# A change to a kernel

A Trainium2 kernel in raw Bass. Each change is traced through the code before it is run; then its result is given, and at the end why.

## The inputs

From the reference program:

~~~python
D_MODEL = 1024
BATCH = 1
SEQ = 512
DEPTH = 2
GRID_W = 64
CTX_LEN = 256
N_EVEN = (DEPTH + 1) // 2
N_ODD = DEPTH // 2
MLA_HEADS = 8
MLA_Q_RANK = 384
MLA_KV_RANK = 256
MLA_NOPE = 64
MLA_ROPE = 32
MLA_V = 64
MLA_QK = MLA_NOPE + MLA_ROPE
GQA_HEADS = 8
GQA_KV_HEADS = 2
GQA_DIM = 64
EVEN_SPLITS = (MLA_Q_RANK, MLA_KV_RANK, MLA_ROPE, GQA_HEADS * GQA_DIM,
               GQA_KV_HEADS * GQA_DIM, GQA_KV_HEADS * GQA_DIM)
EVEN_IN = sum(EVEN_SPLITS)
EVEN_MIX = MLA_HEADS * MLA_V + GQA_HEADS * GQA_DIM
MLSTM_HEADS = 8
MLSTM_QK = 64
MLSTM_V = 128
MLSTM_CONV = 3
MLSTM_CHUNK = 64
ODD_SPLITS = (2 * MLSTM_HEADS * MLSTM_QK, MLSTM_HEADS * MLSTM_V, MLSTM_HEADS * MLSTM_V, 4 * MLSTM_HEADS)
ODD_IN = sum(ODD_SPLITS)
D_FF = 2816
FFN_CONV = 3
Q_BLOCK = 128
ROPE_THETA = 10000.0
EPS = 1e-6
DEPTH_2 = 1
CHUNK = 64
HEAD_DIM = 64
A_HEADS = 4
A_LEFT_CHUNKS = 8
A_BAND = (A_LEFT_CHUNKS + 1) * CHUNK
REL_CLIP = 128
B_HEADS = 4
IDX_HEADS = 4
IDX_DIM = 64
TOPK_MAX = 256
def setup_inputs(seed=0):
    out = dict(first_inputs(seed))
    for name, value in second_inputs(seed + 1).items():
        if name != "x":
            out[name + "_2"] = value
    return out
def setup_inputs(seed=0):
    import zlib
    import numpy as np
    out = dict(_drawn_inputs(seed))
    spreads = {}
    factors = {'norm1_g': 3.468,
     'ffn_conv_b': 6.473,
     'mla_qa_g': 8.0,
     'mla_kva_g': 8.0,
     'mla_q_g': 8.0,
     'mla_k_g': 8.0,
     'gqa_q_g': 8.0,
     'gqa_k_g': 8.0,
     'ml_conv_b': 6.783,
     'ml_out_g': 4.331,
     'g_mix_2': 3.97,
     'qk_gain_a_2': 8.0,
     'rel_bias_2': 8.0,
     'qk_gain_b_2': 8.0,
     'g_idx_k_2': 7.298,
     'conv_b_2': 3.386,
     'lru_ba_2': 36.422,
     'lru_bx_2': 25.45,
     'b_gate_2': 22.596,
     'g_ffn_2': 4.125}
    for name, (base, spread) in spreads.items():
        noise = np.random.default_rng([zlib.crc32(name.encode()), seed]).standard_normal(out[name].shape)
        drawn = base * np.exp(spread * noise) if base else spread * noise
        out[name] = __import__('jax').numpy.asarray(drawn.astype(out[name].dtype))
    for name, factor in factors.items():
        out[name] = (out[name] * factor).astype(out[name].dtype)
    return out
~~~

## The kernel

This version passes the check below. Parts that the changes do not touch are left out, as marked.

~~~python
from contextlib import ExitStack, contextmanager
import numpy as np
import concourse.bass as bass
from concourse import mybir
F32 = mybir.dt.float32
F32R = mybir.dt.float32r
BF16 = mybir.dt.bfloat16
ALU = mybir.AluOpType
ACT = mybir.ActivationFunctionType
AX = mybir.AxisListType
P = 128
D, KD = 1024, 8
LAT, CTX = 512, 256
ALL = LAT + CTX
# ... lines 15 to 35 left out
class Count:
    def __init__(self, sem):
        self.sem, self.base = sem, 0
class Chain:
    def __init__(self, engine, count):
        self.engine, self.count, self.n, self.turn = engine, count, 0, None
    def step(self, instruction):
        instruction.then_inc(self.count.sem, 1)
        self.n += 1
    def sync(self):
        if self.turn is None:
            self.engine.wait_ge(self.count.sem, self.count.base + self.n)
        else:
            i, per = self.turn
            self.engine.wait_ge(self.count.sem, i * per + (self.count.base + self.n))
# ... lines 51 to 82 left out
class Kernel:
    def __init__(self, nc, arrays, stack):
        self.nc, self.d, self.temps = nc, arrays, 0
        sem = lambda name: Count(stack.enter_context(nc.semaphore(name)))
        self.sb = lambda name, shape: stack.enter_context(nc.sbuf_tensor(name, shape, F32))
# ... lines 88 to 92 left out
        for name, count, floats in weight_plan():
# ... lines 94 to 107 left out
        for chunk, (name, _, _) in enumerate(self.chunks):
# ... lines 109 to 129 left out
        self.pe_a = sem("pe_a")
# ... lines 131 to 160 left out
        self.tail_lat = sem("tail_lat")
        self.raw_lat = sem("raw_lat")
# ... lines 163 to 169 stand in the diff
        self.last_rooted = sem("last_rooted")
        self.last_normed = sem("last_normed")
        self.last_turned = sem("last_turned")
        self.last_put = sem("last_put")
# ... lines 174 to 194 left out
        self.psum = stack.enter_context(nc.psum_tensor("pair", [P, 4096], F32))
        self.pairs = [self.psum[:, 1024 * i:1024 * i + 1024] for i in range(4)]
        self.xT = self.sb("xT", [P, KD, ALL])
        self.vec = self.sb("vec", [P, NVEC])
        self.ident = self.sb("ident", [P, P])
        self.ones = self.sb("ones", [P, P])
# ... lines 201 to 203 left out
        self.rinv = self.sb("rinv", [P, ALL])
        self.rcol = self.sb("rcol", [P, ALL // P])
        self.eps = self.sb("eps", [P, 1])
        self.root = self.sb("root", [P, 1])
# ... lines 208 to 210 left out
    def temp(self, name, shape, dtype=F32):
        if self.space is not None and dtype == F32 and \
                self.space_at + int(np.prod(shape[1:])) <= self.space.shape[1]:
            return self.carve(shape)
        self.temps += 1
        return self.nc.sbuf_tensor(f"{name}_{self.temps}", shape, dtype)
# ... lines 217 to 242 left out
    def begin_split(self, names, ahead=True):
        first, (start, count, _) = self.first(names[0]), self.plan[names[-1]]
# ... lines 245 to 253 left out
    def split_high(self, act, chunk, i=0):
# ... lines 255 to 260 left out
        self.nc.scalar.activation(self.w_high[:, n % 2, 0:floats], self.ring[:, chunk % RING, 0:floats],
                                  ACT.Copy).then_inc(self.high_ready.sem, 1)
    def split_half(self, engine, chunk, half):
# ... lines 264 to 266 left out
        to, of = self.w_high[:, n % 2, at], self.ring[:, chunk % RING, at]
# ... lines 268 to 292 left out
    def feature_products(self, chunk, block, cols=256):
# ... lines 294 to 302 left out
    def product(self, pe, out, chunk, kt, cols, block, high, low, tokens, i=0, on_tile=None, lat_done=None):
# ... lines 304 to 322 left out
    def opening(self, pe, jobs, norm):
        cols = lambda chunk: self.chunks[chunk][2] // KD
# ... lines 325 to 340 left out
        for out, chunk, block, rows, done in jobs:
# ... lines 342 to 349 left out
        for _ in range(n):
# ... lines 351 to 354 left out
    def v(self, name, k=0, n=1, rows=P):
        at, _ = VEC[name]
        return self.vec[0:rows, at + k:at + k + n]
# ... lines 358 to 371 left out
        n0, count, _ = self.plan[names[-1]]
# ... lines 373 to 393 left out
def ring_turns(eng, count, body, last_differs=False, start=0):
# ... lines 395 to 407 left out
    summed, turned = K.pe_b, K.pe_c
# ... lines 409 to 414 left out
    bank = lambda c: K.psum[:, 512 * (0, 1, 2, 3, 5)[c % 5]:512 * (0, 1, 2, 3, 5)[c % 5] + 256]
# ... lines 416 to 422 left out
            sp.dma_start(K.xT[:, 0:4, :], K.d["xT"][:, 0:4, :]).then_inc(K.tokens_loaded[0].sem, 16)
            K.send(sp, 2)
            sp.dma_start(K.xT[:, 4:8, :], K.d["xT"][:, 4:8, :]).then_inc(K.tokens_loaded[1].sem, 16)
            K.send(sp, 3)
            sp.dma_start(K.ident[:], K.d["ident"]).then_inc(K.constants_loaded.sem, 16)
# ... lines 428 to 517 left out
    def __init__(self, K, tokens, gain, scale, shift, y, inverted=False):
        self.K, self.parts, self.gain, self.scale, self.shift, self.y = K, spans(tokens), gain, scale, shift, y
        self.tokens = tokens
        self.idle = 8 if inverted else 6
        self.inverted, self.late_context = inverted, not inverted and tokens > LAT
        self.halves = 1
        self.scaled, self.high_done, self.low_done = K.norm_scaled, K.norm_high, K.norm_low
        self.steps = [(j, a, b, k) for j, (a, b) in enumerate(self.parts) for k in range(KD)]
# ... lines 526 to 530 left out
        K = self.K
# ... lines 532 to 540 left out
    def pool(self, pool):
        K = self.K
        pool.wait_ge(K.coef_ready.sem, K.coef_ready.base + 1)
        K.split_half(K.nc.gpsimd, self.first + 1, 0).then_inc(K.half_ready.sem, 1)
        K.split_half(K.nc.gpsimd, self.first + 1, 1).then_inc(K.pool_half.sem, 1)
        pool.wait_ge(K.high_ready.sem, K.split_number[self.first] + 1)
        pool.wait_ge(K.pool_half.sem, K.pool_half.base + 1)
        pool.sem_inc(K.high_ready.sem, 1)
    def act(self, act):
        K = self.K
# ... lines 551 to 567 left out
        K, nc = self.K, self.K.nc
# ... lines 569 to 607 left out
    def end(self):
        for c in (self.scaled, self.high_done, self.low_done):
            c.base += len(self.steps)
        self.K.half_ready.base += self.halves
        self.K.pool_half.base += 1
        self.K.coef_ready.base += 1
        for c in (self.K.ctx_inverted, self.K.ctx_spread, self.K.ctx_copied):
            c.base += self.late_context
def project_stage(K, names, tokens, blocks, store, norm=None):
# ... lines 617 to 623 left out
        def _(sp):
            K.stream(sp, names)
        @block.tensor
        def _(pe):
            if norm:
                K.opening(pe, [(K.pairs[b], first + b // 2, b % 2, P, filled) for b in range(4)], norm)
            for b in range(blocks):
                if b >= 4:
                    pe.wait_ge(free[b % 4].sem, free[b % 4].base + b // 4)
                if norm and b < 4:
                    continue
                K.product(pe, K.pairs[b % 4], first + b // 2, KD, 256, b % 2, K.h_high, K.h_low,
                          tokens).then_inc(filled.sem, 1)
# ... lines 637 to 672 left out
    def __init__(self, K, rows, junk, at, count, scale=1.0):
        self.scale = scale
        self.K, self.rows, self.junk, self.at, self.count = K, rows, junk, at, count
        self.silu_done = K.act_e
# ... lines 677 to 679 left out
    def act(self, act):
        act.wait_ge(self.K.rows_loaded.sem, self.K.rows_loaded.base + 32)
        for n in range(2):
            op = self.K.nc.scalar.activation(self.rows[n], self.rows[n], ACT.Silu)
        op.then_inc(self.silu_done.sem, 1)
    def sum(self, dve, chain, m, chunk):
        K, nc = self.K, self.K.nc
# ... lines 687 to 703 left out
        K, nc = self.K, self.K.nc
# ... lines 705 to 709 left out
    def end(self):
        self.K.rows_loaded.base += 32
        self.silu_done.base += 1
class Modulation:
    def __init__(self, K, c_rows, junk, sums):
        self.K, self.c_rows, self.junk, self.sums = K, c_rows, junk, sums
        self.silu_done = K.act_e
    def send(self, sp):
        sp.dma_start(self.c_rows[:], self.K.d["c_rows"]).then_inc(self.K.loaded.sem, 16)
    def act(self, act):
        act.wait_ge(self.K.loaded.sem, self.K.loaded.base + 16)
        self.K.nc.scalar.activation(self.c_rows[:], self.c_rows[:], ACT.Silu).then_inc(self.silu_done.sem, 1)
    def chunk(self, dve, g):
        K, nc = self.K, self.K.nc
        chain = Chain(dve, K.dve_chain)
        _, c, _ = K.chunks[g]
# ... lines 726 to 739 left out
        K, nc = self.K, self.K.nc
# ... lines 741 to 747 left out
    def __init__(self, K, sq, tokens, gather, spare):
        self.spare = spare[:, 768:]
        self.K, self.sq, self.tokens, self.gather = K, sq, tokens, gather
        self.pieces = spans(tokens) if tokens > LAT else [(0, CTX), (CTX, LAT)]
        self.squared, self.added, self.summed = K.sq_squared, K.sq_added, K.sq_summed
        self.rooted, self.inverted, self.tail_done = K.sq_rooted, K.sq_inverted, K.tail_lat
        self.columns = (K.psum[:, 3072:3076], K.psum[:, 3584:3586])
    def add_columns(self, a, e, buffer, start, stop):
        K = self.K
# ... lines 757 to 770 left out
        K, nc = self.K, self.K.nc
# ... lines 772 to 784 left out
        K, nc = self.K, self.K.nc
# ... lines 786 to 801 left out
        K, nc = self.K, self.K.nc
        before = 0 if self.gather else KD - 1
# ... lines 804 to 807 left out
    def dve(self, dve, k):
        if self.gather and 1 <= k <= KD - 2:
            dve.wait_ge(self.squared.sem, self.squared.base + k + 1)
            if k > 1:
                dve.wait_ge(self.added.sem, self.added.base + k - 1)
            self.K.nc.vector.tensor_tensor(self.sq[:, 0, 0:self.tokens], self.sq[:, 0, 0:self.tokens],
                                           self.sq[:, 1, 0:self.tokens], ALU.add).then_inc(self.added.sem, 1)
    def dve_end(self, dve):
        K = self.K
        dve.wait_ge(self.rooted.sem, self.rooted.base + 1)
        K.nc.vector.reciprocal(K.rcol[:, 0:4], K.rcol[:, 0:4]).then_inc(self.inverted.sem, 1)
    def end(self):
        self.squared.base += KD + 1
        self.added.base += (KD - 2) * self.gather
        self.summed.base += 2 + (KD - 1) * (not self.gather)
        self.rooted.base += 1 + (self.tokens > LAT)
        self.inverted.base += 1
        self.tail_done.base += 1
class Down:
    def __init__(self, K, name, high, low, kt, tokens, gate, stats, sq, hidden, lows):
        self.K, self.name, self.high, self.low, self.kt, self.tokens = K, name, high, low, kt, tokens
        self.gate, self.stats, self.sq, self.hidden, self.lows = gate, stats, sq, hidden, lows
        self.first, self.per = K.first(name), down_blocks(kt)
        self.parts, self.pairs = spans(tokens), 3 if stats else 4
        self.filled, self.product_lat, self.taken = K.pe_c, K.pe_e, K.dve_e
        self.split_tail = stats and tokens > LAT
        self.out = lambda b: K.pairs[(b + 2 * (kt % 2)) % self.pairs if not stats or kt % 2 == 0 else (b + 2) % 3]
        self.squares = Squares(K, sq, tokens, True, self.out(KD - 2)) if stats else None
# ... lines 836 to 838 left out
        K, nc = self.K, self.K.nc
# ... lines 840 to 854 left out
    def act(self, act):
        K, nc = self.K, self.K.nc
        if self.stats:
            nc.scalar.activation(K.root[:], K.eps[:], ACT.Sqrt)
        for c in range(KD // self.per):
            act.wait_ge(self.filled.sem, self.filled.base + c * self.per)
            K.split_high(act, self.first + c + 1)
            for k in range(c * self.per, (c + 1) * self.per) if self.stats else ():
                self.squares.act(act, k, (self.taken.sem, self.taken.base + k + 1))
        if self.stats:
            self.squares.act_end(act)
    def add_left(self, dve):
        K, nc, b = self.K, self.K.nc, KD - 1
# ... lines 868 to 878 left out
        K, nc = self.K, self.K.nc
# ... lines 880 to 906 left out
    def end(self):
        self.filled.base += KD
        self.taken.base += KD
        if self.stats:
            self.squares.end()
            self.product_lat.base += self.split_tail
def ffn_stage(K, layer, part, tokens, high, low, out_gate, norm=None, beside=None, left=None, late=None):
# ... lines 914 to 919 left out
    K.begin_split([name, down_name], ahead=not last)
# ... lines 921 to 939 left out
        block = stack.enter_context(nc.Block())
# ... lines 941 to 969 left out
        def _(pool):
            if norm:
                norm.pool(pool)
# ... lines 973 to 1099 left out
def residual_split_stage(K, name, high, low, kt, per, tokens, gate, raw=None, ahead=True, stats=True,
                         reload=False, beside=None, split=0, highs=0, order=None, last=None):
# ... lines 1102 to 1109 left out
    start, count, _ = K.plan[name]
    own = [g for g in range(start, start + count) if K.chunks[g][0] == name] + [start + count]
    other = [g for g in range(start, start + count) if K.chunks[g][0] != name]
# ... lines 1113 to 1118 left out
        def _(sp):
            if reload:
                sp.dma_start(K.xT[:], K.d["xT"]).then_inc(K.loaded.sem, 16)
            if beside is not None:
                sp.wait_ge(low_ready.sem, low_ready.base + 4)
                beside.send(sp)
            K.stream(sp, [name])
# ... lines 1126 to 1204 left out
            def _(pool):
                half = order[0] // (kt // 2)
                K.split_half(nc.gpsimd, first, half).then_inc(K.half_ready.sem, 1)
                K.split_half(nc.gpsimd, first, 1 - half).then_inc(K.high_ready.sem, 1)
# ... lines 1209 to 1275 left out
def ffn(K, layer, tokens, gate, gain, scale=None, shift=None):
# ... lines 1277 to 1296 left out
def heads_stage(K, names, tiles, tokens, tables, rot, norm):
# ... lines 1298 to 1314 left out
    with ExitStack() as stack:
        sb = lambda name, shape: stack.enter_context(K.temp(name, shape))
# ... lines 1317 to 1321 left out
        block = stack.enter_context(nc.Block())
        @block.sync
        def _(sp):
            sp.dma_start(trig[:], K.d[tables]).then_inc(K.loaded.sem, 16)
            sp.dma_start(rotm[:], K.d[rot]).then_inc(K.loaded.sem, 16)
            K.stream(sp, names)
# ... lines 1328 to 1372 left out
        def _(act):
            norm.act(act)
            def root(j):
# ... lines 1376 to 1379 left out
                nc.scalar.activation(std[0:r, j % 2, :], stat[0:r, 0:tokens], ACT.Sqrt,
                                     bias=K.eps[0:r], scale=t["scale"]).then_inc(std_ready.sem, 1)
# ... lines 1382 to 1406 left out
        def _(dve):
# ... lines 1408 to 1412 left out
            def normalise(j):
# ... lines 1414 to 1421 left out
                to = y1[0:r, j % 3, 0:tokens] if t["rope"] else t["dst"]
                nc.vector.tensor_tensor(to, y0[0:r, j % 2, 0:tokens], factor, ALU.mult).then_inc(normed.sem, 1)
# ... lines 1424 to 1463 left out
    if norm:
        norm.end()
    K.loaded.base += 32
    raw_done.base += n
    normed.base += n - 1
    for c in (stat_done, sq_ready, std_ready, gained):
# ... lines 1470 to 1476 stand in the diff
    K.begin_split(names, ahead)
    with nc.Block() as block:
        @block.sync
        def _(sp):
            K.stream(sp, names)
        @block.tensor
        def _(pe):
            for j, (chunk, last, mms, cols, dst) in enumerate(jobs):
# ... lines 1485 to 1488 left out
                for m, (lhs, rhs) in enumerate(mms):
                    mm = nc.tensor.matmul(K.pairs[j % 4][:, 0:cols], lhs, rhs, start=m == 0, stop=m == len(mms) - 1)
# ... lines 1491 to 1494 left out
        def source(j):
            ps = K.pairs[j % 4][:, 0:jobs[j][3]]
            shape = jobs[j][4].shape
# ... lines 1498 to 1503 stand in the diff
            for j in range(len(jobs)):
# ... lines 1505 to 1514 stand in the diff
                nc.vector.memset(ones, 1.0)
            K.split_fresh_low(dve)
# ... lines 1517 to 1526 stand in the diff
UNITS = 16
STEPS = 7
PEAKS = 7
def attend_stage(K, qT, kT, gqT, gkT, val, mixT, ident_r, c_high, c_low, row_lat, top, parts):
    nc = K.nc
    scored, probed, rowed, weighted = K.pe_a, K.pe_b, K.pe_c, K.pe_d
# ... lines 1533 to 1541 left out
    other = lambda u: slice(64 - 64 * (u % 2), P - 64 * (u % 2))
# ... lines 1543 to 1545 left out
    keys = lambda u: gkT[data(u), u // 4, :] if gqa(u) else kT[:, u - 8, :]
# ... lines 1547 to 1550 left out
    staged, so_far = {}, 0
    for kind, u in order:
        so_far += 1 if kind == doubled else 1 + new_keys(u)
        staged[kind, u] = so_far
# ... lines 1555 to 1558 left out
        pair = 4 + u // 4 if gqa(u) else (u - 8) // 2
# ... lines 1560 to 1564 left out
    scores = lambda g: K.psum[:, 1536 + 512 * (g % 2):2048 + 512 * (g % 2)]
# ... lines 1566 to 1568 left out
    with ExitStack() as stack:
# ... lines 1570 to 1580 left out
        block = stack.enter_context(nc.Block())
        @block.sync
        def _(sp):
            beside.send(sp)
            K.stream(sp, ["w_ada0r"])
        @block.tensor
        def _(pe):
            def peak_piece(u, n):
                b, r = u % 2, slice(0, P) if gqa(u) else slice(0, 96)
                if n == 0:
                    if gqa(u):
                        pe.wait_ge(lows.sem, lows.base + u + 1)
                    else:
                        pe.wait_ge(highs.sem, highs.base + staged[plain, u])
                if PEAKS * (u - 1) + n >= 3:
                    pe.wait_ge(maxed.sem, maxed.base + PEAKS * u + n - 2)
                if n < 3:
                    first = (4, 0, 2)[n]
                    jobs = [(first, 0, LAT, ALL), (first + 1, CTX, LAT, ALL)]
                else:
                    jobs = [(n - 3, 0, 0, LAT)]
# ... lines 1602 to 1604 left out
                mm.then_inc(scored.sem, 1)
# ... lines 1606 to 1611 left out
            def score_step(u, s):
                g, b, r = STEPS * u + s, u % 2, slice(0, 97)
                if s == 0 and u > 0:
                    pe.wait_ge(row_ready.sem, row_ready.base + u + 1)
                    pe.wait_ge(lows.sem, lows.base + u + 1)
                    if gqa(u):
                        pe.wait_ge(highs.sem, highs.base + staged[doubled, u])
                if g >= 2:
                    pe.wait_ge(exped.sem, exped.base + g - 1)
                jobs = [(s, 0, LAT, 0)] if s < 6 else [(4, LAT, ALL, 0), (5, LAT, ALL, CTX)]
                for c, a, e, at in jobs:
                    to, ks = scores(g)[:, at:at + e - a], slice(c * P, c * P + P)
# ... lines 1624 to 1662 left out
        def _(act):
            def stage_stacked(u):
                if new_keys(u):
                    nc.scalar.activation(k_high[:, key_buffer(u), :], gkT[:, u // 4, :], ACT.Copy).then_inc(highs.sem, 1)
                nc.scalar.activation(q_high[data(u), u % 2, :], query(u), ACT.Copy).then_inc(highs.sem, 1)
# ... lines 1668 to 1679 left out
            def place_row(u):
                act.wait_ge(rowed.sem, rowed.base + u + 1)
                to = q_low if gqa(u) else q_high
# ... lines 1683 to 1853 left out
    def __init__(self, K, inv, mixT):
        self.K, self.inv, self.mixT = K, inv, mixT
        self.lat, self.ctx = K.psum[:, 3072:3584], K.psum[:, 3840:4096]
        self.rows, self.sums, self.tile = slice(64, P), slice(0, 64), 3
        self.weighted = K.pe_d.base
        self.scaled = K.last_scaled
    def pe(self, pe, n):
        pass
    def act(self, act, n):
        if n == KD - 1:
            act.wait_ge(self.scaled.sem, self.scaled.base + 2)
# ... lines 1865 to 1881 left out
    def end(self):
        self.scaled.base += 2
# ... lines 1884 to 1887 left out
    raw_done, summed, spread = K.pe_a, K.pe_b, K.pe_c
# ... lines 1889 to 1906 left out
        block = stack.enter_context(nc.Block())
        @block.sync
        def _(sp):
            sp.dma_start(trig[:], K.d["trig_gqa"]).then_inc(K.loaded.sem, 16)
            sp.dma_start(rotm[:], K.d["rot_gqa"]).then_inc(K.loaded.sem, 16)
            sp.dma_start(sel, K.d["sel2"]).then_inc(K.loaded.sem, 16)
            sp.dma_start(back[:], K.d["back"]).then_inc(K.loaded.sem, 16)
            K.stream(sp, ["w_att_in"])
# ... lines 1915 to 2057 left out
    raw_done, summed, spread, valued = K.pe_a, K.pe_b, K.pe_c, K.pe_d
# ... lines 2059 to 2081 left out
        block = stack.enter_context(nc.Block())
        @block.sync
        def _(sp):
            sp.dma_start(trig, K.d["trig_mla"]).then_inc(K.loaded.sem, 16)
            sp.dma_start(rotm[:], K.d["rot_mla"]).then_inc(K.loaded.sem, 16)
            sp.dma_start(sel, K.d["sel"]).then_inc(K.loaded.sem, 16)
            K.stream(sp, ["w_q", "w_kn", "w_va"])
# ... lines 2089 to 2343 left out
def mix0(K):
    nc = K.nc
    with ExitStack() as outer:
        sb = lambda name, shape: outer.enter_context(K.temp(name, shape))
        ident_r = outer.enter_context(nc.sbuf_tensor("ident_r", [P, P], F32R))
        c_high, c_low = (outer.enter_context(nc.sbuf_tensor(n, [P, 5, ALL], F32R)) for n in ("c_high", "c_low"))
        low = sb("low", [P, KD, ALL])
# ... lines 2351 to 2364 left out
        with K.split_weights():
# ... lines 2366 to 2368 left out
            with K.activations(ALL), K.temp("inv", [P, ALL]) as inv:
                residual_split_stage(K, "w_att_out", K.h_high, K.h_low, KD, 2, ALL, 2, raw=lambda k: low[:, k, :],
                                     ahead=False, reload=True, beside=beside, order=[4, 5, 6, 7, 0, 1, 2, 3],
# ... lines 2372 to 2375 left out
QK_ORDER = [4, 5, 6, 7, 0, 1, 2, 3]
def gate_conv_stage(K, qT, kT, keysT, floorT, top, norm):
# ... lines 2378 to 2385 left out
    R = 64
    gates, turns = K.pairs[3], K.pairs[3]
# ... lines 2388 to 2390 left out
    with ExitStack() as stack:
        sb = lambda name, shape: stack.enter_context(K.temp(name, shape))
        gi, gx, soft, run = (sb(n, [R, ALL]) for n in ("gi", "gx", "soft", "run"))
        zero, high = sb("zero", [R, ALL]), sb("high", [R, ALL])
        buf = sb("buf", [P, 2, ALL])
        block = stack.enter_context(nc.Block())
        @block.sync
        def _(sp):
            K.stream(sp, ["w_ml_gate"])
            K.stream(sp, ["w_ml_qk"])
# ... lines 2401 to 2421 left out
        def _(act):
# ... lines 2423 to 2444 left out
            nc.scalar.activation(soft[:], soft[:], ACT.Ln, bias=K.ones[0:R, 0:1]).then_inc(soft_ready.sem, 1)
# ... lines 2446 to 2452 left out
            nc.scalar.activation(soft[:, 0:LAT], gx[:, 0:LAT], ACT.Exp, scale=-1.0).then_inc(floor_ready.sem, 1)
            chain.close()
        @block.gpsimd
        def _(pool):
            norm.pool(pool)
        @block.vector
        def _(dve):
# ... lines 2460 to 2463 left out
            def conv(p):
                dve.wait_ge(tap.sem, tap.base + p + 1)
                b, ps = QK_ORDER[p], product_of(p)
# ... lines 2467 to 2505 left out
            nc.vector.tensor_tensor(gi[:], gi[:], run[:], ALU.subtract).then_inc(keys_ready.sem, 1)
# ... lines 2507 to 2517 left out
            nc.vector.tensor_tensor(gx[:, 0:LAT], high[:, 0:LAT], run[:, 0:LAT], ALU.add).then_inc(tops_ready.sem, 1)
# ... lines 2519 to 2523 left out
            nc.vector.tensor_copy(floorT[:].rearrange("p t c -> p (t c)"), turns[:, 512:512 + 4 * R])
            chain.close()
    norm.end()
    for c, n in ((done, 8), (tap, 8), (silu, 8), (conved, 8), (gate_done, 1), (turned, 2), (soft_ready, 1),
                 (floor_ready, 1), (gate_read, 1), (keys_ready, 1), (tops_ready, 1)):
        c.base += n
# ... lines 2530 to 2536 stand in the diff
    mixed, den_ready, added, normed, diag_ready = K.dve_a, K.dve_b, K.dve_c, K.dve_d, K.dve_e
    out_ready, staged = K.tail_lat, K.pool_a
# ... lines 2539 to 2543 left out
    scores = lambda g: K.psum[:, 512 * (g % 2):512 * (g % 2) + 512]
    tops = lambda d, a, e: K.psum[:, 1024 + 512 * d + a:1024 + 512 * d + e]
    sums = lambda d, t: (2048 + 512 * d + 129 * t) if t < 3 else (3072 + 129 * d)
    turns = K.psum[:, 3584:4096]
    hs = lambda t: K.xT[:, t // 2, LAT + P * (t % 2):LAT + P * (t % 2) + P]
    with ExitStack() as stack:
        sb = lambda name, shape: stack.enter_context(K.temp(name, shape))
        half = lambda name, shape: stack.enter_context(K.temp(name, shape, F32R))
        kS, qS, qL = half("kS", [P, 2, ALL]), half("qS", [P, 2, LAT]), half("qL", [P, 2, LAT])
        own = lambda h: slice(64 * (h % 2), 64 * (h % 2) + 64)
        other = lambda h: own(h + 1)
        prob = sb("prob", [P, 2, 2, 6 * LAT])
        hn, junk = heads_of(K), sb("junk", [P, P])
# ... lines 2557 to 2563 stand in the diff
        @block.sync
        def _(sp):
            sp.dma_start(causal[:], K.d["causal"]).then_inc(K.loaded.sem, 16)
        @block.gpsimd
        def _(pool):
# ... lines 2569 to 2583 stand in the diff
                    pool.wait_ge(scored.sem, scored.base + JOBS * (h - 1))
                chain.step(nc.gpsimd.tensor_copy(qS[r, b, :], qT[r, h // 2, :]))
                chain.step(nc.gpsimd.tensor_copy(kS[r, b, :], kT[r, h // 2, :]))
                nc.gpsimd.tensor_copy(qS[o, b, :], qT[r, h // 2, :])
                chain.sync()
                for to in (r, o):
                    nc.gpsimd.tensor_tensor(qL[to, b, :], qT[r, h // 2, :], qS[r, b, :].bitcast(F32), ALU.subtract)
                nc.gpsimd.tensor_tensor(kS[o, b, :], kT[r, h // 2, :], kS[r, b, :].bitcast(F32),
                                        ALU.subtract).then_inc(staged.sem, 1)
                if h >= 3:
                    root(h - 3)
            root(HEADS - 3)
            root(HEADS - 2)
            chain.close()
# ... lines 2598 to 2606 stand in the diff
                    mm = nc.tensor.matmul(tops(d, 0, LAT), both[:, row:row + 1].broadcast_to([P, P]), top[:],
                                          start=True, stop=True)
# ... lines 2609 to 2624 stand in the diff
                    pe.wait_ge(mixed.sem, mixed.base + JOBS * h + JOBS)
                if h > 0:
# ... lines 2627 to 2630 left out
                for d, t in GROUPS[n]:
                    keys = [4, 5] + (list(range(t + 1)) if d == 0 else list(range(t, 4)))
# ... lines 2633 to 2635 left out
                if n in (0, 3, 4):
                    mm.then_inc(summed.sem, 1)
            def turn(h):
                pe.wait_ge(normed.sem, normed.base + h + 1)
                if h > 0:
                    pe.wait_ge(out_ready.sem, out_ready.base + h)
# ... lines 2642 to 2645 left out
            for h in range(HEADS + 1):
# ... lines 2647 to 2650 left out
                if h == HEADS:
                    pe.wait_ge(out_ready.sem, out_ready.base + h - 2)
# ... lines 2653 to 2674 left out
        @block.scalar
        def _(act):
# ... lines 2677 to 2683 stand in the diff
                        col = 32 * d + h
                        op = nc.scalar.activation(weight(h, d, s, lo, hi), tops(d, lo, hi), ACT.Exp,
# ... lines 2686 to 2691 stand in the diff
                for t in range(4):
                    nc.scalar.activation(hs(t), K.psum[:, sums(0, t):sums(0, t) + P], ACT.Identity,
                                         scale=den[:, 0, t:t + 1]).then_inc(first_read.sem, 1)
            def square(h):
                chain = Chain(act, K.act_chain)
                for t in range(4):
# ... lines 2698 to 2700 left out
                    op = nc.scalar.activation(junk[:], hs(t), ACT.Square, accum_out=squares[:, t:t + 1])
                    if t < 3:
# ... lines 2703 to 2710 stand in the diff
                    read_first(h - 1)
                if ahead:
# ... lines 2713 to 2721 left out
        def _(dve):
            chain = Chain(dve, K.dve_chain)
            def mix(h, j):
                g, s = JOBS * h + j, order[j]
                dve.wait_ge(scored.sem, scored.base + g + 1)
# ... lines 2727 to 2732 left out
            def open_corners(h):
                dve.wait_ge(spread.sem, spread.base + h + 1)
                if h >= 2:
                    dve.wait_ge(summed.sem, summed.base + 3 * (h - 1))
# ... lines 2737 to 2742 left out
                op.then_inc(diag_ready.sem, 1)
            def divisors(h):
                dve.wait_ge(summed.sem, summed.base + 3 * h + 3)
# ... lines 2746 to 2764 left out
            def norm_heads(h):
# ... lines 2766 to 2768 left out
                nc.vector.tensor_tensor(hn.rearrange("p (k u) c -> p k u c", k=2),
                                        K.xT[:, 0:2, LAT:ALL].rearrange("p k (u c) -> p k u c", u=2),
                                        ss[:].rearrange("p (k u) -> p k u", k=2).unsqueeze(3).broadcast_to([P, 2, 2, P]),
# ... lines 2772 to 2787 stand in the diff
                now, one_back, two_back = h < HEADS, 1 <= h < HEADS, h >= 2
                if now:
# ... lines 2790 to 2803 left out
            chain.close()
    K.loaded.base += 16
# ... lines 2806 to 2812 stand in the diff
        self.K, self.floorT, self.sig, self.yT, self.hn, self.junk, self.den, self.ss = K, floorT, sig, yT, hn, junk, den, ss
        self.summed = K.pe_c.base
        self.turns = K.psum[:, 3584:4096]
        self.steps = ((K.last_divided, 1), (K.last_read, 4), (K.last_added, 4), (K.last_rooted, 1), (K.last_normed, 1),
                      (K.last_turned, 1), (K.last_put, 1))
# ... lines 2818 to 2823 left out
        K = self.K
# ... lines 2825 to 2829 left out
    def act(self, act, n):
        K, nc = self.K, self.K.nc
# ... lines 2832 to 2836 left out
        if n in (2, 3):
# ... lines 2838 to 2842 left out
            if n == 3:
                nc.scalar.activation(self.ss, self.ss, ACT.Sqrt, bias=K.eps[:], scale=1.0 / P).then_inc(K.last_rooted.sem, 1)
            chain.close()
        if n == KD - 1:
            act.wait_ge(K.last_put.sem, K.last_put.base + 1)
    def dve(self, dve, chain, n):
        K, nc, den, ss, h = self.K, self.K.nc, self.den, self.ss, HEADS - 1
        if n == 0:
            dve.wait_ge(K.pe_c.sem, self.summed)
# ... lines 2852 to 2868 left out
        if n == 3:
# ... lines 2870 to 2872 left out
            nc.vector.tensor_tensor(self.hn.rearrange("p (k u) c -> p k u c", k=2),
                                    K.xT[:, 0:2, LAT:ALL].rearrange("p k (u c) -> p k u c", u=2),
                                    ss.rearrange("p (k u) -> p k u", k=2).unsqueeze(3).broadcast_to([P, 2, 2, P]),
# ... lines 2876 to 2883 stand in the diff
def mix1(K):
# ... lines 2885 to 2907 stand in the diff
                                     ahead=False, order=list(range(KD)),
                                     last=LastHead(K, floorT, sig, yT, heads_of(K), junk, den, ss))
def layer1(K):
    at = VEC["ada_b0"][0]
    K.mod = K.vec[:, at:at + 96].rearrange("p (j n) -> p n j", j=2)
# ... lines 2913 to 2916 left out
def values_stage(K, hd, iwT, iw, pen, rel, best, rl, val, cc, soft, halved):
# ... lines 2918 to 2925 left out
    bank = lambda n: K.psum[:, 512 * (n % 8):512 * (n % 8) + 512]
# ... lines 2927 to 2929 left out
    with nc.Block() as block:
        @block.sync
        def _(sp):
            sp.dma_start(rel[:], K.d["rel"]).then_inc(K.loaded.sem, 16)
            K.stream(sp, ["w2_v"])
            K.stream(sp, ["w2_c"])
# ... lines 2936 to 2962 left out
        def _(act):
            K.split_fresh_high(act)
            chain = Chain(act, K.act_chain)
            def soft_rates():
# ... lines 2967 to 2970 left out
                nc.scalar.activation(soft[:, 0:4], soft[:, 0:4], ACT.Ln, bias=K.ones[:, 0:1]).then_inc(K.soft_done.sem, 1)
# ... lines 2972 to 3043 left out
        for _ in range(TOPK // 8):
# ... lines 3045 to 3054 left out
def merge_stage(K, hd, cc, val, pen, rel, qpad, late, soft, halved):
# ... lines 3056 to 3066 left out
    scored, turned, summed, spread_ready = K.pair_scored, K.pair_turned, K.pair_summed, K.pair_spread
# ... lines 3068 to 3071 left out
    bank = lambda n: K.psum[:, 512 * n:512 * n + LAT]
# ... lines 3073 to 3083 left out
    spread = lambda u: K.rinv[:, P * (u % 2):P * (u % 2) + P]
# ... lines 3085 to 3087 left out
        kind, t, pair = PAIRS_IN[u]
# ... lines 3089 to 3102 left out
    high, low = (lambda k: late[:, high_tiles[k], :]), (lambda k: late[:, low_tiles[k], :])
# ... lines 3104 to 3106 left out
    root = lambda t: bank(4 + t) if t < 3 else K.rinv[:, 0:LAT]
    with ExitStack() as stack:
        sb = lambda name, shape: stack.enter_context(K.temp(name, shape))
# ... lines 3110 to 3112 left out
        block = stack.enter_context(nc.Block())
        @block.sync
        def _(sp):
            K.stream(sp, ["w2_merge_a", "w2_lru", "w2_merge_b"])
        @block.tensor
        def _(pe):
            def scores(v):
                kind, t, pair = PAIRS_IN[v]
                if v >= 1:
                    pe.wait_ge(lowest_ready.sem, lowest_ready.base + 2 * v)
                for h in range(2):
                    mm = nc.tensor.matmul(score_bank(v, h), hd[half(h), 4 * kind + pair, column(v)],
                                          hd[half(h), 4 * kind + 2 + pair, 0:keys_of(v)], start=True, stop=True)
                mm.then_inc(scored.sem, 1)
# ... lines 3127 to 3478 left out
    def __init__(self, K, gate_tile, hd, cc):
        self.K, self.out, self.part = K, cc[:, KD - 1, :], hd[:, 10, :]
        self.gates = [gate_tile(q) for q in (22, 23)]
        self.banks = [K.psum[:, 2048:2560], K.psum[:, 2560:3072]]
        self.merged = K.last_scaled
    def pe(self, pe, n):
        pass
    def act(self, act, n):
        if n == KD - 1:
            act.wait_ge(self.merged.sem, self.merged.base + 1)
# ... lines 3489 to 3499 left out
    def end(self):
        self.merged.base += 1
# ... lines 3502 to 3504 left out
        sb = lambda name, shape: outer.enter_context(K.temp(name, shape))
# ... lines 3506 to 3546 left out
        def _(sp):
            sp.wait_ge(K.stored.sem, 16 * KD)
# ... lines 3549 to 3745 left out
~~~

## The check

Each version is built for the chip and then run in the instruction-level simulator with its race detector on. The run must end, and the outputs must be finite and agree with the reference within bounds. A version can fail by a data race, a semaphore race, a deadlock, NaN or inf, wrong values, a read of memory that it has not written, or a refusal by the build. The simulator fills memory that was never written with NaN and refuses most reads of bytes that still belong to an earlier tile.

## Change 1, to the kernel above

~~~diff
--- before.py
+++ after.py
@@ -163,7 +163,6 @@
         self.raw_ctx = sem("raw_ctx")
         self.pair_normed = sem("pair_normed")
         self.head_high = sem("head_high")
-        self.head_low = sem("head_low")
         self.last_divided = sem("last_divided")
         self.last_read = sem("last_read")
         self.last_added = sem("last_added")
@@ -1470,7 +1469,8 @@
         c.base += sum(normal)
     for c in (rot_done, sin_ready, rotated):
         c.base += sum(roped)
-def token_major_stage(K, names, jobs, ones=None, ahead=True):
+STAGE_AT = 10
+def token_major_stage(K, names, jobs, ones=None, ahead=True, stage=None):
     nc = K.nc
     filled, free = K.pe_a, K.free
     starts = [j == 0 or jobs[j - 1][0] != jobs[j][0] for j in range(len(jobs))]
@@ -1498,6 +1498,10 @@
             if len(shape) == 4:
                 return ps.rearrange("p (g a c) -> p g a c", g=shape[1], a=shape[2])
             return ps.rearrange("p (h c) -> p h c", h=shape[1]) if len(shape) == 3 else ps
+        if stage is not None:
+            @block.gpsimd
+            def _(pool):
+                stage.pool(pool)
         @block.scalar
         def _(act):
             K.split_fresh_high(act)
@@ -1505,10 +1509,14 @@
                 if starts[j]:
                     act.wait_ge(filled.sem, filled.base + j)
                     K.split_high(act, jobs[j][0] + 1)
+                if stage is not None and j == STAGE_AT:
+                    stage.act(act)
                 if j % 2 == 1:
                     continue
                 act.wait_ge(filled.sem, filled.base + j + 1)
                 nc.scalar.activation(jobs[j][4], source(j), ACT.Copy).then_inc(free[j % 4].sem, 1)
+            if stage is not None:
+                nc.scalar.activation(K.root[:], K.eps[:], ACT.Exp)
         @block.vector
         def _(dve):
             if ones is not None:
@@ -1517,10 +1525,14 @@
             for j in range(len(jobs)):
                 if starts[j]:
                     K.split_low(dve, jobs[j][0] + 1)
+                if stage is not None and j == STAGE_AT:
+                    stage.dve(dve)
                 if j % 2 == 0:
                     continue
                 dve.wait_ge(filled.sem, filled.base + j + 1)
                 nc.vector.tensor_copy(jobs[j][4], source(j)).then_inc(free[j % 4].sem, 1)
+    if stage is not None:
+        stage.end()
     filled.base += len(jobs)
     for s in range(4):
         free[s].base += len(range(s, len(jobs), 4))
@@ -2530,7 +2542,37 @@
 HEADS = 8
 def heads_of(K):
     return K.rinv[:, 0:LAT].rearrange("p (t c) -> p t c", t=4)
-def mlstm_stage(K, qT, kT, keysT, floorT, top, val, sig, yT):
+class OutGates:
+    def __init__(self, K, own):
+        self.K, self.own, self.count = K, own, own.shape[1]
+    def head(self, h):
+        k = 2 + 2 * (h - self.count)
+        return self.own[:, h, :] if h < self.count else self.K.xT[:, k:k + 2, LAT:ALL]
+    def as_head(self, ap, h):
+        return ap if h < self.count else ap.rearrange("p (a c) -> p a c", a=2)
+class HeadZero:
+    def __init__(self, K, qT, kT, both, keys, high, low):
+        self.K, self.both, self.keys, self.high, self.low = K, both, keys, high, low
+        self.k, self.q = kT[0:64, 0, :], qT[0:64, 0, :]
+        self.lower, self.upper = slice(0, 64), slice(64, P)
+    def pool(self, pool):
+        for r in (self.lower, self.upper):
+            self.K.nc.gpsimd.tensor_copy(self.both[r, :], self.K.ident[r, r])
+    def act(self, act):
+        K, nc = self.K, self.K.nc
+        nc.scalar.activation(self.high[self.lower, :], self.q, ACT.Copy).then_inc(K.head_high.sem, 1)
+        nc.scalar.activation(self.keys[self.lower, :], self.k, ACT.Copy).then_inc(K.head_high.sem, 1)
+    def dve(self, dve):
+        K, nc = self.K, self.K.nc
+        nc.vector.tensor_copy(self.high[self.upper, :], self.q)
+        dve.wait_ge(K.head_high.sem, K.head_high.base + 1)
+        for r in (self.lower, self.upper):
+            nc.vector.tensor_tensor(self.low[r, :], self.q, self.high[self.lower, :].bitcast(F32), ALU.subtract)
+        dve.wait_ge(K.head_high.sem, K.head_high.base + 2)
+        nc.vector.tensor_tensor(self.keys[self.upper, :], self.k, self.keys[self.lower, :].bitcast(F32), ALU.subtract)
+    def end(self):
+        self.K.head_high.base += 2
+def mlstm_stage(K, qT, kT, keysT, floorT, top, val, sig, yT, zero):
     nc = K.nc
     spread, scored, summed, turned = K.pe_a, K.pe_b, K.pe_c, K.pe_d
     weighed, rooted, first_read = K.act_a, K.act_b, K.act_c
@@ -2557,7 +2599,7 @@
         den, ss = sb("den", [P, 2, 4]), sb("ss", [P, 4])
         squares, exponent = sb("squares", [P, 4]), sb("exponent", [P, 4])
         causal = sb("causal", [P, 2, P])
-        both = stack.enter_context(K.temp("both", [P, 64], F32R))
+        both = zero.both
         block = stack.enter_context(nc.Block())
         weight = lambda h, d, s, a, e: prob[:, h % 2, d, s * LAT + a:s * LAT + e]
         corners = lambda h: prob[:, h % 2, :, 0:4 * (LAT + P)].rearrange("p d (s t) -> p d s t", s=4)[:, :, :, 0:P]
@@ -2569,15 +2611,13 @@
             chain = Chain(pool, K.pool_chain)
             def root(h):
                 pool.wait_ge(squared.sem, squared.base + h + 1)
-                pool.wait_ge(staged.sem, staged.base + min(h + 4, HEADS))
+                pool.wait_ge(staged.sem, staged.base + min(h + 3, HEADS - 1))
                 chain.step(nc.gpsimd.tensor_scalar(ss[:], squares[:], 1.0 / P, EPS, ALU.mult, ALU.add))
                 chain.sync()
                 nc.gpsimd.tensor_tensor(ss[:], ss[:], exponent[:], ALU.pow).then_inc(rooted.sem, 1)
                 pool.wait_ge(rooted.sem, rooted.base + h + 1)
             chain.step(nc.gpsimd.memset(exponent[:], -0.5))
             chain.sync()
-            nc.gpsimd.tensor_copy(both[0:64, :], K.ident[0:64, 0:64])
-            nc.gpsimd.tensor_copy(both[64:P, :], K.ident[64:P, 64:P]).then_inc(staged.sem, 1)
             for h in range(1, HEADS):
                 b, r, o = h % 2, own(h), other(h)
                 if h >= 2:
@@ -2598,9 +2638,7 @@
         @block.tensor
         def _(pe):
             def spread_tops(h):
-                if h == 0:
-                    pe.wait_ge(staged.sem, staged.base + 1)
-                else:
+                if h > 0:
                     pe.wait_ge(weighed.sem, weighed.base + JOBS * h)
                 for d in range(2):
                     row = 32 * d + h
@@ -2609,16 +2647,16 @@
                 mm.then_inc(spread.sem, 1)
             def score(h, j):
                 g, s = JOBS * h + j, order[j]
-                if j == 0 and h == 0:
-                    pe.wait_ge(K.head_low.sem, K.head_low.base + 1)
-                elif j == 0:
-                    pe.wait_ge(staged.sem, staged.base + h + 1)
+                if j == 0 and h > 0:
+                    pe.wait_ge(staged.sem, staged.base + h)
                 if g >= 2:
                     pe.wait_ge(mixed.sem, mixed.base + g - 1)
                 b, keys = h % 2, slice(s * P, s * P + P)
-                nc.tensor.matmul(scores(g), kS[:, b, keys], qS[:, b, :], start=True, stop=False)
-                nc.tensor.matmul(scores(g), kS[:, b, keys], qL[:, b, :],
-                                 start=False, stop=True).then_inc(scored.sem, 1)
+                to, k_both, q_both, q_rest = scores(g), kS[:, b, keys], qS[:, b, :], qL[:, b, :]
+                if h == 0:
+                    k_both, q_both, q_rest = zero.keys[:, keys], zero.high[:], zero.low[:]
+                nc.tensor.matmul(to, k_both, q_both, start=True, stop=False)
+                nc.tensor.matmul(to, k_both, q_rest, start=False, stop=True).then_inc(scored.sem, 1)
             GROUPS = (((0, 0), (0, 1), (0, 2)), ((1, 0),), ((1, 1),), ((1, 2),), ((0, 3), (1, 3)))
             def weighted_sums(h, n):
                 if n == 0:
@@ -2677,7 +2715,9 @@
             def weigh(h, j):
                 s = order[j]
                 if j == 0:
-                    act.wait_ge(diag_ready.sem, diag_ready.base + h + 1)
+                    act.wait_ge(spread.sem, spread.base + h + 1)
+                    if h >= 2:
+                        act.wait_ge(summed.sem, summed.base + 3 * (h - 1))
                 for d in range(2):
                     lo, hi = beyond(s, d)
                     if hi > lo:
@@ -2686,6 +2726,7 @@
                                                   bias=keysT[:, s, col:col + 1], scale=-1.0)
                 op.then_inc(weighed.sem, 1)
             def weigh_corners(h):
+                act.wait_ge(diag_ready.sem, diag_ready.base + h + 1)
                 nc.scalar.activation(corners(h), corners(h), ACT.Exp, scale=-1.0)
             def read_first(h):
                 act.wait_ge(den_ready.sem, den_ready.base + h + 1)
@@ -2703,8 +2744,6 @@
                         chain.step(op)
                 op.then_inc(squared.sem, 1)
                 chain.close()
-            nc.scalar.activation(qS[own(0), 0, :], qT[own(0), 0, :], ACT.Copy).then_inc(K.head_high.sem, 1)
-            nc.scalar.activation(kS[own(0), 0, :], kT[own(0), 0, :], ACT.Copy).then_inc(K.head_high.sem, 1)
             for h in range(-1, HEADS):
                 ahead, back = h + 1 < HEADS, h >= 1
                 if back:
@@ -2772,16 +2811,8 @@
                                         ALU.mult).then_inc(normed.sem, 1)
             def put_out(h):
                 dve.wait_ge(turned.sem, turned.base + h + 1)
-                nc.vector.scalar_tensor_tensor(yT[:, h, 0:LAT], turns, K.v("out_g", h), sig[:, h, :],
-                                               ALU.mult, ALU.mult).then_inc(out_ready.sem, 1)
-            r, o = own(0), other(0)
-            dve.wait_ge(K.head_high.sem, K.head_high.base + 1)
-            nc.vector.tensor_copy(qS[o, 0, :], qT[r, 0, :])
-            for to in (r, o):
-                nc.vector.tensor_tensor(qL[to, 0, :], qT[r, 0, :], qS[r, 0, :].bitcast(F32), ALU.subtract)
-            dve.wait_ge(K.head_high.sem, K.head_high.base + 2)
-            nc.vector.tensor_tensor(kS[o, 0, :], kT[r, 0, :], kS[r, 0, :].bitcast(F32),
-                                    ALU.subtract).then_inc(K.head_low.sem, 1)
+                nc.vector.scalar_tensor_tensor(sig.as_head(yT[:, h, 0:LAT], h), sig.as_head(turns, h), K.v("out_g", h),
+                                               sig.head(h), ALU.mult, ALU.mult).then_inc(out_ready.sem, 1)
             dve.wait_ge(K.loaded.sem, K.loaded.base + 16)
             open_corners(0)
             for h in range(HEADS + 1):
@@ -2806,7 +2837,7 @@
     for c, n in ((spread, HEADS), (scored, JOBS * HEADS), (summed, 3 * HEADS), (turned, HEADS - 1),
                  (weighed, JOBS * HEADS), (rooted, HEADS - 1), (squared, HEADS - 1), (first_read, 4 * HEADS - 4), (mixed, JOBS * HEADS),
                  (den_ready, HEADS - 1), (added, 4 * HEADS - 4), (normed, HEADS - 1), (diag_ready, HEADS),
-                 (out_ready, HEADS - 1), (staged, HEADS), (K.head_high, 2), (K.head_low, 1)):
+                 (out_ready, HEADS - 1), (staged, HEADS - 1)):
         c.base += n
 class LastHead:
     def __init__(self, K, floorT, sig, yT, hn, junk, den, ss):
@@ -2876,8 +2907,9 @@
                                     ALU.mult).then_inc(K.last_normed.sem, 1)
         if n == 6:
             dve.wait_ge(K.last_turned.sem, K.last_turned.base + 1)
-            nc.vector.scalar_tensor_tensor(self.yT[:, h, 0:LAT], self.turns, K.v("out_g", h), self.sig[:, h, :],
-                                           ALU.mult, ALU.mult).then_inc(K.last_put.sem, 1)
+            as_head = self.sig.as_head
+            nc.vector.scalar_tensor_tensor(as_head(self.yT[:, h, 0:LAT], h), as_head(self.turns, h), K.v("out_g", h),
+                                           self.sig.head(h), ALU.mult, ALU.mult).then_inc(K.last_put.sem, 1)
     def end(self):
         for c, n in self.steps:
             c.base += n
@@ -2885,23 +2917,25 @@
     nc = K.nc
     with ExitStack() as outer:
         sb = lambda name, shape: outer.enter_context(K.temp(name, shape))
-        keysT, floorT = sb("keysT", [P, 6, 64]), sb("floorT", [P, 4, 64])
+        keysT, floorT = sb("keysT", [P, 6, 64]), K.rinv[:, LAT:ALL].rearrange("p (t c) -> p t c", t=4)
         top = outer.enter_context(K.temp("top", [P, LAT], F32R))
-        qT, kT, sig = sb("qT", [P, 4, LAT]), sb("kT", [P, 4, ALL]), sb("sig", [P, 8, LAT])
+        qT, kT, sig = sb("qT", [P, 4, LAT]), sb("kT", [P, 4, ALL]), OutGates(K, sb("sig", [P, 5, LAT]))
         val = sb("val", [P, 6, 8, 129])
+        zero = HeadZero(K, qT, kT, *(outer.enter_context(K.temp(n, [P, cols], F32R)) for n, cols in (
+            ("both", 64), ("keys", ALL), ("high", LAT), ("low", LAT))))
         with K.split_weights(), K.activations(ALL):
             with K.arena(val):
-                y = sig[:, 0:3, :]
+                y = sig.own[:, 0:3, :]
                 gate_conv_stage(K, qT, kT, keysT, floorT, top, Norm(K, ALL, K.v("norm1_1", 0, 8), 1, 0, y))
             project_stage(K, ["w_ml_o"], LAT, 8, lambda b: ("act", lambda act, ps: nc.scalar.activation(
-                sig[:, b, :], ps[:, 0:LAT], ACT.Sigmoid)))
+                sig.head(b), sig.as_head(ps[:, 0:LAT], b), ACT.Sigmoid)))
             g = K.first("w_ml_v")
             token_major_stage(K, ["w_ml_v"], [
                 (g + c, t == 5, K.token_products(g + c, t, 256), 256, val[:, t, 2 * c:2 * c + 2, 0:128])
                 for c in range(4) for t in range(6)],
-                ones=val[:].rearrange("p t h c -> p (t h) c")[:, :, 128:129], ahead=False)
+                ones=val[:].rearrange("p t h c -> p (t h) c")[:, :, 128:129], ahead=False, stage=zero)
         with K.temp("yT", [P, KD, LAT]) as yT:
-            mlstm_stage(K, qT, kT, keysT, floorT, top, val, sig, yT)
+            mlstm_stage(K, qT, kT, keysT, floorT, top, val, sig, yT, zero)
             with K.split_weights(), K.activations(LAT), K.arena(val), \
                     K.temp("junk", [P, P]) as junk, K.temp("den", [P, 2, 4]) as den, K.temp("ss", [P, 4]) as ss:
                 residual_split_stage(K, "w_ml_out", K.h_high, K.h_low, KD, 2, LAT, 2, raw=lambda k: yT[:, k, :],
~~~

### Trace

1. Hunks in order.
- H1: semaphore `head_low` removed.
- H2: `STAGE_AT = 10`; `token_major_stage` gains `stage`.
- H3: new GpSimd block running `stage.pool`.
- H4: ScalarE runs `stage.act` at j = 10, and a trailing `Exp` from `K.eps` into `K.root`.
- H5: VectorE runs `stage.dve` at j = 10; `stage.end()` follows the block.
- H6: `OutGates` places heads 0 to 4 in `sig`, 5 to 7 in `xT` context columns; `HeadZero` writes `both`, `keys`, `high`, `low`, using `head_high`.
- H7: `both = zero.both`.
- H8: `root` waits on `staged` for one less; the `both` copies and their increment go.
- H9, H10: TensorE drops its head-0 waits on `staged` and `head_low`; head 0 reads the `zero` tensors.
- H11, H12: `weigh` waits on `spread` and `summed`; the `diag_ready` wait moves to `weigh_corners`.
- H13, H14: head-0 staging leaves `mlstm_stage`; `put_out` uses `sig.head`.
- H15: bases: `staged` HEADS − 1; `head_high` and `head_low` dropped.
- H16: `LastHead` uses `sig.head`.
- H17: `floorT` moves to `K.rinv[:, LAT:ALL]`; `sig` shrinks to 5 rows; four new F32R tensors.

2. Count of `staged`. The pool now increments once per head h = 1..7, so 7 in all, equal to HEADS − 1. `score` waits for base + h: h = 1 needs 1, h = 7 needs 7, each reached after that head's staging. `root(h − 3)` runs after staging head h, when h increments are issued: root(0) waits 3 at h = 3, root(4) waits 7 at h = 7, root(5) and root(6) wait min(8, 7) and min(9, 7), both 7. Every value is reachable.

3. Count of `head_high`. There are 4 × 6 = 24 jobs, so j = 10 occurs once per engine. ScalarE increments twice, VectorE waits for base + 1 and base + 2, and `end` adds 2. Is there a cycle? ScalarE reaches `stage.act` after `filled.base + 10` (job 9) and possibly the `starts` wait; neither needs VectorE beyond its j = 9. VectorE at j = 10 waits only on ScalarE. No deadlock arises.

4. Hazards inside `HeadZero.dve`. The copy writes `high[64:128]`; the subtractions read `q` and `high[0:64]`, which ScalarE wrote, behind `head_high.base + 1`. The last subtraction reads `keys[0:64]` behind base + 2. No VectorE instruction reads what its neighbour wrote. Both SBUF inputs start at partition 0, so the two-quadrant hang described in the Trainium skill, "VectorE: DVE Perf Modes", does not apply. The copy now precedes the wait, but it touches partitions that ScalarE does not. Shapes: `q` and `high[r]` are [64, 512]; `k` and `keys[r]` are [64, 768].

5. Removed waits for head 0. TensorE reads `zero.both`, `zero.keys`, `zero.high`, `zero.low` without a wait. Their writers sit in the earlier `nc.Block()`, and the final writes carry no increment. What orders them is the block end, whose code is not printed. `nc.vector.memset(ones, 1.0)` in that same block carries no increment and fills `val`, which `mlstm_stage` receives. All bytes are written: `both` rows 0:64 and 64:128 from `ident[r, r]`, each [64, 64]; `keys`, `high` and `low` each get both halves. `qT` and `kT` come from `gate_conv_stage`, two blocks earlier.

6. Moved wait in `weigh`. The old `diag_ready` wait implied VectorE's `spread.base + h + 1` and `summed.base + 3 * (h - 1)`; both are now stated directly, so the `tops` data and the reuse of `prob[:, h % 2]` stay ordered. It also implied that `open_corners(h)` had finished. `tops(d)` lies at PSUM columns 1024 + 512d, banks 2 and 3 on all 128 partitions. ScalarE reads those banks in `weigh(h, 0)` as soon as `spread` arrives. `open_corners(h)` is released by the same `spread` value, which TensorE increments on the `tops` matmuls. The Trainium skill, "PSUM — Partial Sum Buffer", states that two engines on one bank and quadrant collide, reads against reads and disjoint columns included. The body of `open_corners` (lines 2737 to 2742) is left out, so its operand is not shown. The printed wait on `spread` has as its only product the `tops` banks, and `weigh_corners` applies `Exp` in place to `corners(h)`, which `open_corners` signals through `diag_ready`. For h = 0: VectorE waits `K.loaded` for the `causal` DMA, then `spread.base + 1`; ScalarE waits only `spread.base + 1`. For h = 3 both wait `spread` 4 and `summed` 6. No printed line orders `weigh(h, 0)` and `open_corners(h)` on banks 2 and 3 any longer.

7. Could another wait close step 6? For h = 0 the ScalarE loop starts at h = −1 with `back` false. If lines 2713 to 2721 call `weigh_corners` before the first `weigh`, the `diag_ready` wait still precedes it; that order is left out. With that order the new `spread` and `summed` waits in `weigh` would be implied already and the old code would have run `weigh_corners` with no wait at all on VectorE's writes. Since the passing `weigh_corners` had no wait, `weigh(h, 0)` must precede it. So `weigh(h, 0)` runs without `diag_ready`, and the suspicion stays open. In `prob`, the corners are columns s × 640 to s × 640 + 128, the diagonal blocks; `beyond` is not printed, so overlap with `weight` writes is not shown.

8. Rewrite of `tops`. `spread_tops(h)` waits `weighed.base + JOBS * h`. Before, `weighed` implied `diag_ready`, so `open_corners(h − 1)` had ended. Now that holds only if `weigh_corners` precedes the last `weigh` of the head, or through TensorE's waits on `mixed`, which VectorE issues after `open_corners`. The call order is left out; this is a second possible race on the same banks.

9. `OutGates` addresses. Heads 5, 6, 7 give k = 2, 4, 6, so `xT[:, 2:8, 512:768]`, shape [128, 2, 256], matching `as_head` of 512 columns. `hs(t)` uses `xT[:, 0:2, LAT:]`, which is disjoint. The context columns are read by the norm in `gate_conv_stage` before `project_stage` writes them, and the later residual stage runs on LAT tokens. `y = sig.own[:, 0:3, :]` fits in 5 rows.

10. `floorT` in `rinv[:, 512:768]` is 4 × 64 columns, disjoint from `heads_of` at 0:512. The norm over ALL tokens may use these columns, and the copy into `floorT` is VectorE's last instruction in that stage. The norm's uses of `rinv` are left out, so no conflict is shown.

11. Space per partition: freed 3 × 2048 + 1024 = 7168 bytes; added 3072 + 2048 + 2048 = 7168, plus 256 for `both` held longer. Growth is small.

12. The trailing `Exp` reads `eps` and writes `root` on ScalarE alone, next to a copy into `val`; it shares no bytes with that copy.

13. Weighing. Counts, shapes and space agree, and no deadlock appears. The moved wait of H11 leaves ScalarE's reads of banks 2 and 3 in `weigh(h, 0)` unordered against `open_corners(h)`, which the same `spread` increment releases, first at head 0. The uncertainty is that the operand of `open_corners` is not printed, and that both accesses would be reads. The forecast is a data race in the form of a PSUM bank conflict.

Verdict before the run: it fails with a data race (chance of passing: 42 in 100).

### Result

The version failed with a data race.

~~~text
PsumBankConflict: PSUM bank conflict (core 0): DVE READ(pair) and the earlier Activation READ(pair) both use PSUM bank 2, partitions 0-31, and nothing orders them: the earlier instruction is Activation instruction #578 and engine DVE is only synchronized with Activation instructions through #575.
Prior Instruction I-11902 : ACT Activation out=[dt.float32@prob_62_set+2560:[[12288, 128], [1, 512]]] in=[dt.float32@pair_set+1024:[[4096, 128], [1, 512]], dt.float32@keysT_44_set+320:[[384, 128], [1, 1]], -1, 0] func=ActivationFunctionType.Exp 
Current Instruction I-12126 : DVE TensorScalarPtr wait:S[pe_a]>=198 out=[dt.float32@prob_62_set:[[12288, 128], [1, 128]]] in=[dt.float32@pair_set+1024:[[4096, 128], [1, 128]], dt.float32@keysT_44_set:[[384, 128], [1, 1]], dt.float32@causal_68_set:[[256, 128], [1, 128]]] op0=AluOpType.subtract reverse0=False op1=AluOpType.max reverse1=False apply_transpose=False is_tensor_scalar_addr=False is_scalar_tensor_tensor=True is_tensor_tensor_scan=False negate_second_output=False 
~~~

## Trying a fix

Step 6 found it: `keysT` offsets 320 and 0 put both reads at head 0, ScalarE in `weigh`, VectorE likely in `open_corners`, in bank 2 at column 1024. Both need only `spread` (`pe_a`). `weigh` must again wait for `diag_ready`, which also answers step 8.

~~~diff
--- before.py
+++ after.py
@@ -2716,7 +2716,5 @@
                 s = order[j]
                 if j == 0:
-                    act.wait_ge(spread.sem, spread.base + h + 1)
-                    if h >= 2:
-                        act.wait_ge(summed.sem, summed.base + 3 * (h - 1))
+                    act.wait_ge(diag_ready.sem, diag_ready.base + h + 1)
                 for d in range(2):
                     lo, hi = beyond(s, d)
~~~

ScalarE now starts each head's `weigh` after the VectorE increment that ends `open_corners`, as in the passing version; that increment follows the `spread` and `summed` waits, so both stay implied. No count or space changes, and the kept wait in `weigh_corners` is merely redundant. The risk is a fault this stop hid: head 0's unawaited `zero` tensors, `floorT` in `rinv`, or gates in `xT`. The block boundary and disjoint columns make these unlikely. Chance of passing: 86 in 100.

The patched version passed the check.

The run confirms that the restored `diag_ready` wait clears the conflict and that no hidden fault shows in the simulator; no chip was used. The patch cures the fault by taking back H11; the rest of change 1 stays. "Both need only `spread`" is false: VectorE first passes `dve.wait_ge(K.loaded.sem, K.loaded.base + 16)`, which orders nothing against ScalarE. Calling the wait in `weigh_corners` redundant rests on a left-out call order.

## Why change 1 failed

The rule is in the message and in the Trainium skill, "PSUM — Partial Sum Buffer": two engines may not use one bank and quadrant at once, reads against reads included. Before the change, `weigh` waited for `diag_ready`, which `op.then_inc(diag_ready.sem, 1)` raises at the end of `open_corners`. H11 replaced that wait by the waits on `spread` and `summed`, which let both engines into bank 2 at head 0. On a chip the fault shows when the two reads overlap in time: the page reports a collision error and wrong data for colliding readers.

The trace in hindsight. Step 6 decided it, naming the engines, the banks and the lost wait. One detail in step 3 is false: ScalarE skips odd jobs, so its last `filled` wait before `stage.act` is job 8's `filled.base + 9`, not `filled.base + 10` for job 9; the finding of no deadlock there stands. Step 6 inferred the operand of `open_corners` from its wait, the body being left out; the message shows a VectorE read of bank 2 that waits on `pe_a`, as `open_corners` does, settling that doubt and step 13's doubt about two reads. Two details are too wide: in step 4 the copy writes partitions that ScalarE does not touch, but both engines read `q`, which needs no order; in step 5 the memset fills only the `128:129` column of each head in `val`. Step 7 inferred the call order from left-out lines; the result agrees at head 0. Step 8's second possible race rested on unprinted order; the patched version restores the wait that closes it. Steps 5 and 10 rested on unprinted code; the patched version keeps those lines, so the simulator accepts them, while the chip is not run.

To carry over. When a wait on another engine's semaphore is replaced by the producer's waits that it implied, check whether it also kept two engines' accesses to one PSUM bank and quadrant apart. Any two such accesses need an order, two reads included.
